# A change to a kernel

A Trainium2 kernel in raw Bass. Each change is traced through the code before it is run; then its result is given, and at the end why.

## The inputs

From the reference program:

~~~python
D_MODEL = 1024
BATCH = 1
SEQ = 512
DEPTH = 1
D_MIX = D_MODEL
N_GROUPS = 4
GROUP = D_MIX // N_GROUPS
HEAD_DIM = 64
LRU_BLOCKS = GROUP // HEAD_DIM
LRU_BLOCK_DIM = GROUP // LRU_BLOCKS
LRU_CONV = 4
LRU_C = 8.0
SC_CONV = 3
FOX_HEADS = GROUP // HEAD_DIM
NSA_HEADS = GROUP // HEAD_DIM
CMP_LEN = 32
CMP_STRIDE = 16
CMP_HIDDEN = 128
SLC_BLOCK = 64
SLC_TOPK = 16
WINDOW = 512
Q_BLOCK = 128
REL_BUCKETS = 32
REL_MAX_DIST = 128
D_FF = ((8 * D_MODEL // 3 + 255) // 256) * 256
NEG_INF = -1e30
BIG = 1e30
RMS_EPS = 1e-6
C_LRU_X = 0
C_LRU_G = C_LRU_X + GROUP
C_SC_B = C_LRU_G + GROUP
C_SC_C = C_SC_B + GROUP
C_SC_X = C_SC_C + GROUP
C_FOX_Q = C_SC_X + GROUP
C_FOX_K = C_FOX_Q + GROUP
C_FOX_V = C_FOX_K + GROUP
C_FOX_F = C_FOX_V + GROUP
C_NSA_Q = C_FOX_F + FOX_HEADS
C_NSA_KV = C_NSA_Q + GROUP
C_NSA_G = C_NSA_KV + 6 * HEAD_DIM
N_IN = C_NSA_G + 3 * NSA_HEADS
DEPTH_2 = 4
N_MIXERS = 3
GRID_W = 64
EPS = 1e-6
CONV_WIDTH = 31
NAT_HEADS = 16
NAT_MAX_KH = 8
NAT_KW = 16
def setup_inputs(seed=0):
    out = dict(first_inputs(seed))
    for name, value in second_inputs(seed + 1).items():
        if name != "x":
            out[name + "_2"] = value
    return out
def setup_inputs(seed=0):
    import zlib
    import numpy as np
    out = dict(_drawn_inputs(seed))
    spreads = {}
    factors = {'lru_b_gates': 8.0,
     'fox_f_bias': 27.944,
     'fox_qk_norm': 4.907,
     'nsa_qk_norm': 5.835,
     'nsa_gate_bias': 8.0,
     'norm_ffn': 3.622,
     'norm1_g_2': 2.846,
     'conv_b_in_2': 3.824,
     'conv_ln_g_2': 3.867,
     'conv_ln_b_2': 3.996,
     'nat_q_norm_g_2': 8.0,
     'nat_k_norm_g_2': 8.0,
     'nat_rpb_2': 50.414,
     'ret_gn_g_2': 26.617,
     'norm2_g_2': 5.169,
     'conv_dw_b_2': 3.264,
     'ffn_dw_b_2': 5.319}
    for name, (base, spread) in spreads.items():
        noise = np.random.default_rng([zlib.crc32(name.encode()), seed]).standard_normal(out[name].shape)
        drawn = base * np.exp(spread * noise) if base else spread * noise
        out[name] = __import__('jax').numpy.asarray(drawn.astype(out[name].dtype))
    for name, factor in factors.items():
        out[name] = (out[name] * factor).astype(out[name].dtype)
    return out
~~~

## The kernel

This version passes the check below. Parts that the changes do not touch are left out, as marked.

~~~python
import itertools
import math
from collections import deque
from contextlib import ExitStack
import numpy as np
import concourse.bass as bass
from concourse import mybir
T = 512
D = 1024
DC = 8
FFC = 22
EPS = 1e-6
# ... lines 13 to 15 left out
NRAW = 4
NSPLIT = 3
# ... lines 18 to 36 left out
    out, at = {}, 0
# ... lines 38 to 76 left out
    def __init__(self, aps, free=()):
        self.spare = deque((ap, free) for ap in aps)
    def get(self):
        return Slot(self, *self.spare.popleft())
class Slot:
    def __init__(self, ring, ap, free):
        self.ring, self.ap, self.free = ring, ap, free
# ... lines 84 to 88 left out
    def wait_ge(self, sem, value):
        if self.passed.get(id(sem), 0) < value:
            self.passed[id(sem)] = value
            self.e.wait_ge(sem, value)
class Count:
    def wait_ge(self, *a):
        return self
    def then_inc(self, *a):
        return self
# ... lines 98 to 102 left out
def build(nc, wst, xin, prm, cst, gatew, cmpw1, cmpw2, relm, natb, rope, dist, fgw, out):
# ... lines 104 to 107 left out
    MUL, ADD, SUB, MAX, MIN = ALU.mult, ALU.add, ALU.subtract, ALU.max, ALU.min
    AX = mybir.AxisListType.X
    with ExitStack() as ctx:
        def sb(name, shape, dt=f32):
# ... lines 112 to 119 left out
        RAW = sb("RAW", [128, NRAW, 1024])
        WH = sb("WH", [128, NSPLIT, 1024], f32r)
        WL = sb("WL", [128, NSPLIT, 1024], f32r)
        BI = sb("BI", [128, 4, ML])
# ... lines 124 to 135 left out
        TR, PR = sb("TR", [128, NTILE, T], f32r), sb("PR", [128, 2, 4, T], f32r)
# ... lines 137 to 142 left out
        first_in, fg_in = sem("first_in"), sem("fg_in")
# ... lines 144 to 146 left out
        dve_made, act_made, pool_made, pe_made = sem("dve_made"), sem("act_made"), sem("pool_made"), sem("pe_made")
        out_stored = sem("out_stored")
        counted, value = {}, {}
        def did(s, *events, by=1):
            n = counted.get(id(s), 0) + by
            counted[id(s)] = n
            for event in events:
                value[event] = (s, n)
            return s, by
        def at(event):
            return value.get(event, (None, 0)) if counted["dry"] else value[event]
# ... lines 158 to 181 left out
        def walk(steps):
            ids = itertools.count()
            def step(name, *args):
                i = next(ids)
                if name in steps:
                    steps[name](i, *args)
                return i
            tiles = Ring([TT[:, i, :] for i in range(NTILE)])
            rounded = {id(ap): TR[:, i, :] for i, (ap, _) in enumerate(tiles.spare)}
            pads = Ring([PD[:, i, :] for i in range(NPAD)])
            banks = Ring([p[:, :] for p in PSB])
            state = {"tile": 0, "loaded": 0, "split": 0, "small": 0, "beat": 0}
# ... lines 194 to 206 left out
            def split_block():
                if state["split"]:
                    load_block()
                step("split_block", state["split"])
                state["split"] += 1
            def take_tile():
                b, j = divmod(state["tile"], 8)
                if j == 0:
                    while state["split"] < min(b + (NSPLIT if b else 2), N_BLOCKS):
                        split_block()
                state["tile"] += 1
                return b, j, j == 7 or state["tile"] == N_TILES
# ... lines 219 to 224 stand in the diff
            load_block()
            for k in range(1, 8):
# ... lines 227 to 234 stand in the diff
            fetch(CST[:, 384:NCST], cst[:, 384:NCST], cst2_in, "cst2")
            for _ in range(NRAW - 3):
                load_block()
            for h in range(4):
                fetch(BI[:, h, :], relm[h, :, :], bias_in[h], ("rel_in", h))
            fetch(GW[:, :], gatew, gw_in, "gw")
            fetch(PRM[:, n1:NPRM], prm[:, n1:NPRM], prm2_in, "prm2")
            def later(fn, delay=3, first=False):
                due = state["tile"] + delay
                if not first:
                    bg.append((due, fn))
                    return
                n = len(soon)
                while n and soon[n - 1][0] > due:
                    n -= 1
                soon.insert(n, (due, fn))
# ... lines 251 to 316 left out
            def split_to(k, src, made, buf=None):
                i = step("split_to", k, src, made)
                if buf is not None:
                    buf.done((i, "lo"))
                return (HH[:, k, :], HL[:, k, :], (i, "lo"))
            def new_norm(name, first=0, by_col=False):
                return {"by_col": by_col, "gain": lambda k: pcol(name, first + k), "mv": [], "z": None}
            def norm_chunk(n, k, *x_made):
# ... lines 325 to 327 left out
                i = step("norm_chunk", k, n["by_col"], n["gain"](k), x_made, s.ap, s.free, n["sq"].ap, n.get("sum"))
                n["mv"].append((XH[:, k, :], XL[:, k, :], (i, "lo")))
# ... lines 330 to 334 left out
            def first_chunk(n, k):
                i = step("first_chunk", k, n["gain"](k), ("x", k))
                n["mv"].append((XH[:, k, :], XL[:, k, :], (i, "lo")))
# ... lines 338 to 367 left out
            def head_norm(buf, made, gain):
# ... lines 369 to 371 left out
                def go():
# ... lines 373 to 375 left out
                    j = step("head_gain", buf.ap, gain, bank.ap, (j, "rs"))
                    got.append((j, "hn"))
                    bank.done((j, "hn"))
                later(go, 5, first=True)
                return got
            def to_tokens(buf, made, dst):
# ... lines 382 to 388 left out
                later(go, first=True)
                return got
            def attend(units, every, beside={}):
# ... lines 392 to 440 left out
                def beat(n):
                    def f():
                        if 0 <= n - 3 < len(units):
                            values(n - 3)
                        if 0 <= n - 2 < len(units):
                            turn(n - 2)
                        if 0 <= n - 1 < len(units):
                            normalise(n - 1)
                        if n < len(units):
                            scores(n)
                        if n in beside:
                            beside[n]()
                    return f
                at0 = max(state["tile"] + 4, state["beat"])
                for n in range(len(units) + 3):
                    bg.append((at0 + every * n, beat(n)))
                state["beat"] = at0 + every * (len(units) + 3)
            step("set_eps")
            norm = new_norm("norm_mix")
            z, bank = tiles.get(), banks.get()
            cleared = step("clear", z.ap, ())
            i = step("warm", bank.ap, (), z.ap[:, 0:128], z.ap[:, 0:256], (cleared, "zero"), 5)
# ... lines 463 to 468 stand in the diff
                if k == 0:
                    step("split_first")
# ... lines 471 to 479 stand in the diff
            for h in range(2):
                later(lambda h=h: step("fg_mac", h, fw.ap, fb.ap, fb.free), 8 + 8 * h, first=True)
            fw.done("fg_mm")
            step("gain", G8[:, 0:1], pcol("fox_qk"), 0.125, "g8a", ())
            step("gain", G8[:, 1:2], pcol("nsa_qk"), 0.125, "g8b", ())
            n_mix = norm
            mixed = [None] * 8
            def out_norm(g, bufs, made):
                acc, s = tiles.get(), tiles.get()
                i = step("two_squares", acc.ap, acc.free, s.ap, s.free, bufs[0].ap, bufs[1].ap, made)
                s.done((i, "sum"))
                def go():
                    r = tiles.get()
                    q = rsqrt_of(r, acc, (i, "sum"), ones, 256)
                    def scale():
                        for c in range(2):
                            j = step("head_gain", bufs[c].ap, pcol("out_norm", 2 * g + c), r.ap, q)
                            mixed[OUT_ORDER.index(2 * g + c)] = split_to(2 * g + c, bufs[c].ap, (j, "hn"), bufs[c])
                        r.done((j, "hn"))
                    if g in (0, 2):
                        later(scale, 4, first=True)
                    else:
                        scale()
                later(go, {0: 8, 1: 8, 2: 6, 3: 3}[g], first=True)
            def lru_in(c, bank, made):
                pad, xc = pads.get(), tiles.get()
                step("clear", pad.ap[:, 0:3], pad.free)
# ... lines 507 to 511 left out
                if c == 1:
                    later(lru_gates, 8, first=True)
            def lru_gates():
# ... lines 515 to 523 left out
                for c, (xc, r, g, th, i) in enumerate(parts):
                    def roots(c=c, xc=xc, r=r, g=g, th=th, i=i):
# ... lines 526 to 532 left out
                        later(go, first=True)
                    later(roots, 2 + 4 * c, first=True)
            def lru_gate(c, bank, made):
# ... lines 536 to 544 left out
                later(go, first=True)
# ... lines 546 to 554 left out
                later(end, first=True)
# ... lines 556 to 561 left out
            def sc_x(c, bank, made):
                pad = pads.get()
                step("clear", pad.ap[:, 0:2], pad.free)
                z = scaled_in(bank.ap, bank, n_mix, made)
                cb = st["c", c][0]
                i = step("times_bank", pad.ap[:, 2:514], bank.ap, cb.ap, (z, st["c", c][1]))
                i = step("taps", bank.ap, (), bank.ap, pad.ap, (i, "m"), "sc_conv_w", c, 2, 3, 0.0)
                pad.done((i, "taps"))
                bb, b_made = st["b", c]
                i = step("times_bank", cb.ap, bank.ap, bb.ap, ((i, "taps"), b_made))
                bank.done((i, "m"))
                bb.done((i, "m"))
                st["yb", c] = (cb, (i, "m"))
                if c == 1:
# ... lines 576 to 583 stand in the diff
                    bank = banks.get()
                    i = step("forget", f.ap, z, bank.ap, bank.free, t.ap, t.free, fz.ap, (fz_clear, "zero"))
                    f.done((i, "mm"))
                    bank.done((i, "y"))
                    t.done((i, "f"))
                    st["gt"] = (i, "gt")
                    st["forget"] = (i, "f")
                def total():
                    bank, one = banks.get(), tiles.get()
                    i = step("forget_sum", fz.ap, st["forget"], bank.ap, bank.free, one.ap[c4], one.free, cbuf.ap[c4],
                             cbuf.free)
                    fz.done((i, "tr"))
                    for y in (bank, one):
                        y.done("cum")
                later(fold, 3, first=True)
                later(total, 10, first=True)
# ... lines 600 to 608 left out
            def fox(j, bank, made):
# ... lines 610 to 634 left out
                attend([dict(q=q.ap, k=[k.ap, k.ap], made=(qt, kt), u=u, W=128 * (u + 1), extra=(extra, cum_made),
# ... lines 636 to 639 left out
            def nsa_kv(j, bank, made):
                b = tiles.get()
                z = scaled(b.ap, bank, n_mix, made, b.free)
                if j == 0:
# ... lines 644 to 646 left out
                        def f():
                            s = blk[l0 // 8]
                            i = step("cmp_block", l0, b.ap, z, s.ap, s.free)
                            laid[l0] = (i, "blk")
                            if l0 == 24:
                                b.done((i, "blk"))
                        return f
                    def product(l0):
                        def f():
                            if l0 == 0:
                                st["cb"] = banks.get()
                            bk = st["cb"]
                            i = step("cmp_product", l0, bk.ap, bk.free, blk[l0 // 8].ap, laid[l0])
                            if l0 < 24:
                                return
                            hid = tiles.get()
                            j = step("cmp_gelu", hid.ap, hid.free, bk.ap, (i, "mm"))
                            bk.done((j, "f"))
                            st["hid"] = (hid, (j, "f"))
                            for s in blk:
                                s.done((i, "mm"))
                            for k in range(8):
                                fetch(X[:, k, :], xin[k, :, :], x_in[k], ("x_back", k), (i, "mm"))
# ... lines 670 to 690 left out
                    for l0 in range(0, 32, 8):
                        later(block(l0), 2 + l0 // 2, first=True)
                    for l0 in range(0, 32, 8):
                        later(product(l0), 22 + l0 // 8)
                    later(go, 28)
                elif j == 1:
# ... lines 697 to 699 left out
                    def swap():
                        for p in range(2):
                            fetch(half(other.ap, 1 - p), half(b.ap, p), swap_in, "swapped", got[0], *other.free)
                    later(swap, 7, first=True)
# ... lines 704 to 706 left out
            def nsa_q(c, bank, made):
# ... lines 708 to 755 left out
                for u in (3, 2, 1, 0):
                    for br in range(2):
                        units.append(dict(
                            q=b.ap, k=[kb.ap, other.ap] if br == 0 else [other.ap, kb.ap], made=(qt, kt, swapped), u=u,
                            W=128 * (u + 1), extra=None, bias=[causal(BI[:, 2 * c + p, :], u) for p in range(2)],
                            bias_made=(("rel_in", 2 * c), ("rel_in", 2 * c + 1)),
                            gate=lambda u=u, br=br: [GT[:, u, n:n + 1] for n in (4 + 4 * br + 2 * c, 5 + 4 * br + 2 * c)],
                            gate_made=lambda: (st["gt"],),
                            v=lambda j, br=br: [vt.ap[:, 128 * j + 64 * br:128 * j + 64 * br + 64]] * 2, v_made=(vtok,),
                            ob=out, start=(u, br) == (3, 0), stop=False, after=after if (u, br) == (0, 1) else None))
                attend(units, (4, 3)[c], {1: cmp_scores, 4: cmp_soft, 6: cmp_turn, 10: cmp_values})
            MIX = ([(fox, j) for j in range(6)] + [(nsa_kv, j) for j in range(3)]
                   + [(nsa_q, 0), (nsa_q, 1)] + [(lru_in, 0), (lru_in, 1), (lru_gate, 0), (lru_gate, 1)]
# ... lines 769 to 777 stand in the diff
            norm_end(norm)
            def residual(nxt, x_back=False):
                def evac(m, bank, made):
                    x_made = add_x(bank, m, made, *((("x_back", m),) if x_back else ()))
                    if nxt is not None:
                        norm_chunk(nxt, m, x_made)
                return evac
            def ffn(norm, nxt, layer, final=False):
                hid = {}
                cur = {}
                def pair(m, b, made):
# ... lines 789 to 791 left out
                    else:
# ... lines 793 to 795 left out
                        hid[m // 2] = split_to(m // 2, b.ap, (i, "m"), b)
# ... lines 797 to 799 left out
                def conv(m, bank, made, off):
                    ch = (off + m // 2) + (22 if m % 2 == 0 else 0)
                    pad = pads.get()
                    step("clear", pad.ap[:, 0:1], pad.free)
                    step("clear", pad.ap[:, 513:514], ())
# ... lines 805 to 812 left out
                    else:
# ... lines 814 to 816 left out
                        hid[m // 2] = split_to(m // 2, b.ap, (j, "m"), b)
                fn = plain if layer is None else conv
                for n, (a, b) in enumerate(FF_PARTS):
                    hid.clear()
# ... lines 821 to 827 left out
                    if final:
                        def end(m, bank, made):
                            x_made = add_x(bank, m, made)
                            fetch(out[m, :, :], X[:, m, :], out_stored, ("out", m), x_made)
# ... lines 832 to 834 left out
            step("gain", G8[:, 2:3], pcol("nat_q"), 0.125, "g8c", ("prm2",))
# ... lines 836 to 846 left out
            def conv_layer(norm, nxt, ci, bias_free):
# ... lines 848 to 858 left out
                def pool_taps(ch, a, b):
                    j0 = taps_pe(ch["c"])
                    for n in range(a, b):
                        s = stage.get()
                        before = ch["first"].ap if n == 1 else ch["po"].ap
                        i = step("pool_tap", s.ap, (ch["u"], *s.free, *ch["po"].free), ch["pad"].ap[:, j0 + n:j0 + n + T],
# ... lines 865 to 881 left out
                def finish(ch):
# ... lines 883 to 897 left out
                    if c == 0:
                        later(pivot, 13, first=True)
                        later(pivot_sum, 20, first=True)
                        cur["four"] = banks.get()
                        return
                    if c == 1:
                        for k in range(2):
                            o, made = outs[k]
                            outs[k] = (o, (step("less_pivot", o.ap, cur["four"].ap, made, ("pivot_sum", ci)), "o"))
                            later(lambda k=k: square(k), 13, first=True)
                    elif c < 7:
                        later(lambda: square(c), 4 if c == 5 else 13, first=True)
                    if c in (1, 3, 5):
                        later(lambda: add_four(c - 1), 13 if c == 5 else 20, first=True)
# ... lines 912 to 948 left out
                def evac(m, bank, made):
                    c = m // 2
                    n_four = 4 * FOURS[c]
                    if m % 2 == 0:
# ... lines 953 to 959 left out
                        later(gate, 3, first=True)
# ... lines 961 to 966 left out
                    step("clear", pad.ap[:, 0:15], pad.free)
                    step("clear", pad.ap[:, 527:542], ())
# ... lines 969 to 975 left out
                    ch = cur["ch"] = dict(c=c, pad=pad, u=(i, "u"), own=banks.get(), acc=banks.get(), po=stage.get(),
# ... lines 977 to 980 left out
                    for x in range(4):
                        rows = pad.ap[32 * x:32 * x + 32, 0:width]
                        shifts = bass.AP(rows.tensor, rows.offset, [rows.ap[0], [1, 4], [1, width]])
                        if c == 7 and x > 1:
                            step("fetch_act", four.ap[:, x, 0:width], shifts, fours_in2, ("fours2", ci), (ch["u"], *four.free))
                            continue
                        fetch(four.ap[:, x, 0:width], shifts, fours_in, fours, ch["u"], *four.free)
# ... lines 988 to 1000 left out
                    later(pe_taps, 14, first=True)
# ... lines 1002 to 1015 left out
                split_block()
# ... lines 1017 to 1038 left out
                for k, (o, _) in enumerate(outs):
# ... lines 1040 to 1047 left out
                    y.done((i, "lo"))
                    mv.append((HH[:, k, :], HL[:, k, :], (i, "lo")))
# ... lines 1050 to 1054 left out
            def nat_layer(norm, nxt, bias_free):
                mv = [None] * 8
                cur = {}
                slot_free = [bias_free] * 4
# ... lines 1059 to 1061 left out
                def start():
# ... lines 1063 to 1068 left out
                    later(turn, 6, first=True)
                def to_values(t, bank, made):
# ... lines 1071 to 1079 left out
                    fetch(s.ap[0:64, :], above.ap[64:128, :], shift_in, event, above_made, *s.free)
                    fetch(s.ap[64:128, :], below.ap[0:64, :], shift_in, event, below_made)
                    cur["v1"].append(s)
                def evac(m, bank, made):
# ... lines 1084 to 1086 left out
                    if kind == 0:
                        for h in (2 * c, 2 * c + 1):
                            fetch(BI[:, h % 4, 0:3 * NKEY], natb[h, :, :], bias_in[h % 4], ("nat_in", h),
                                  *slot_free[h % 4])
# ... lines 1091 to 1098 left out
                    def scores(n):
                        us = (2 * n, 2 * n + 1)
                        pair = banks.get(), banks.get()
                        ss = spread.get(), spread.get()
                        mx, nm, sm, rc = small(4), small(4), small(4), small(4)
                        bias = [[BI[:, (2 * c + p) % 4, NKEY * x:NKEY * x + NKEY] for p in range(2)]
                                for x in ((0, 1), (1, 2))[n]]
                        i = step("nat_scores", q.ap, k.ap, (qt[0], kt[0]), us, [x.ap for x in pair],
                                 [y for x in pair for y in x.free], [s.ap for s in ss], [y for s in ss for y in s.free],
                                 bias, 2 * c, mx, nm, sm)
                        for p in range(2):
                            pair[p].done((i, "max", 1, p))
                        st["max"] = (i, "max", 1, 1)
# ... lines 1112 to 1117 stand in the diff
                        i = step("nat_normalise", [s.ap for s in ss], sm, rc, made)
                        flight[n] = (ss, i)
                    def turn(n):
                        ss, i0 = flight[n]
                        bks, slots = (banks.get(), banks.get()), (turned.get(), turned.get())
                        i = step("nat_turn", [s.ap for s in ss], i0, [x.ap for x in slots],
                                 [y for x in slots for y in x.free], [x.ap for x in bks], [y for x in bks for y in x.free])
                        for m in range(2):
                            ss[m].done((i, "tr", m))
                            bks[m].done((i, "pt", m))
                        flight[n] = (slots, i)
                    def values(n):
                        if n == 0:
                            cur["ob"] = banks.get()
                        slots, i0 = flight.pop(n)
                        ob = cur["ob"]
                        at_head = [128 * (c % 4) + 64 * p for p in range(2)]
                        v = [[[x.ap[:, y:y + 64] for x in blocks[u]] for y in at_head]
                             for u in (2 * n, 2 * n + 1)]
                        i = step("nat_values", ob.ap, 2 * n, v, [x.ap for x in slots], i0,
                                 (*v_made, *(ob.free if n == 0 else ())))
                        for m in range(2):
# ... lines 1140 to 1147 stand in the diff
                        pt_free[0] = pt_free[1] = ((i, "pv"),)
                        y = tiles.get()
                        i = step("copy_out", y.ap.rearrange("p (r c) -> p r c", c=64),
                                 ob.ap.rearrange("p (c r) -> p r c", r=8), ((i, "pv"), *y.free))
                        ob.done((i, "y"))
                        mv[c] = split_to(c, y.ap, (i, "y"), y)
                    def beat(n):
                        def f():
                            if 0 <= n - 3 < 2:
                                values(n - 3)
                            if 0 <= n - 2 < 2:
                                turn(n - 2)
                            if 0 <= n - 1 < 2:
                                normalise(n - 1)
                            if n < 2:
# ... lines 1163 to 1172 stand in the diff
                norm_end(norm)
                i = step("ret_gains", *(small(8) for _ in range(6)))
                st["lg"] = (i, "lg")
                linear(mv, 8, residual(nxt), wide=WIDE, late=7)
                return (st["max"],)
            def ret_layer(norm, nxt, bias_free):
                fetch(cosv, rope[0, :, :], bias_in[1], "cos", *bias_free)
                fetch(sinv, rope[1, :, :], bias_in[2], "sin", *bias_free)
                fetch(dv, dist, bias_in[3], "dist", *bias_free)
# ... lines 1182 to 1184 left out
                def start():
# ... lines 1186 to 1193 left out
                    later(turn, 8)
                def head(h):
# ... lines 1196 to 1199 left out
                    later(decay, 20)
                    def halves():
                        hi, lo = tiles.get(), tiles.get()
                        return hi, lo, rounded[id(hi.ap)], rounded[id(lo.ap)], (*hi.free, *lo.free)
# ... lines 1204 to 1219 left out
                    def scores(j):
                        def f():
                            bank = banks.get()
                            i = step("ret_scores", j, [x[2:4] for x in qk], cur["qk"], bank.ap, bank.free,
                                     (st["dm"], *pt_free[0], *pt_free[1]))
                            bank.done((i, "lo"))
                            if j == 3:
                                cur["p"] = (i, "lo")
                                dm_free[0] = ((i, "p"),)
                                for hi, lo, *_ in qk:
                                    hi.done((i, "mm"))
                                    lo.done((i, "mm"))
                        return f
                    def to_values(t, bank, made):
                        hi, lo, *parts = halves()
                        i = step("to_values", *parts, bank.ap, rt[:, t:t + 1], (made, st["rt"]))
                        bank.done((i, "lo"))
                        vts.append((hi, lo, parts, (i, "lo")))
                    def values(u):
# ... lines 1239 to 1242 left out
                        if u == 3:
                            pt_free[0] = pt_free[1] = ((i, "mm"),)
                            for hi, lo, *_ in vts:
                                hi.done((i, "mm"))
                                lo.done((i, "mm"))
# ... lines 1248 to 1254 left out
                    def beat(u):
                        def f():
                            if u == 0:
                                cur["mv"], cur["rs"] = small(8), small(4)
                            if u < 4:
                                values(u)
                            if u > 0:
                                centre(u - 1)
                        return f
# ... lines 1264 to 1270 left out
                    def finish(c):
                        def f():
                            bank = banks.get()
                            os = [cur["o", u] for u in range(4)]
                            g, g_made = gs[c]
                            i = step("ret_out", c, [o.ap for o, _ in os], os[3][1], bank.ap, bank.free, g.ap, g_made,
                                     pcol("ret_gn", 4 * h + c))
                            bank.done((i, "m"))
                            mvs[4 * (h % 2) + c] = split_to(4 * (h % 2) + c, g.ap, (i, "m"), g)
                            if c == 3:
                                for o, _ in os:
                                    o.done((i, "tr"))
                        return f
                    linear(norm["mv"], 4, rotate, mid=start if h == 0 else None, pace=1)
                    for j in range(4):
                        later(scores(j), 10 + 4 * j)
                    by_tokens(norm["mv"], to_values)
                    for u in range(5):
                        later(beat(u), 6 + 4 * u)
                    linear(norm["mv"], 4, gate, pace=1)
                    later(silus, 0 if h == 3 else 2)
                    for c in range(4):
                        later(finish(c), (64 if h == 2 else 0) + 4 + 2 * c)
# ... lines 1294 to 1312 left out
        def tensor(e):
            w = Waits(e)
            def mac(i, o, after, first, last, b, j, h, l, events):
                wh, wl = (x[:, b % NSPLIT, 128 * j:128 * j + 128] for x in (WH, WL))
                for event in after:
                    w.wait_ge(*at(event))
                w.wait_ge(*at("lo_first" if b == 0 and j < 4 else ("lo", b)))
# ... lines 1320 to 1324 left out
            def mac_tokens(i, o, after, first, last, b, j, t, h, l, events):
                wh, wl = (x[:, b % NSPLIT, 128 * j:128 * j + 512] for x in (WH, WL))
# ... lines 1327 to 1329 left out
                w.wait_ge(*at(("lo", b)))
# ... lines 1331 to 1365 left out
            def pair_turn(i, sp, n, made, tp, bank_free, parts, slot_free):
# ... lines 1367 to 1392 left out
            def nat_turn(i, ss, i0, slots, slot_free, bks, bank_free):
# ... lines 1394 to 1418 left out
            def fg_mac(i, h, fw, o, o_free):
# ... lines 1420 to 1423 left out
                for x in range(4):
                    k = 4 * h + x
                    w.wait_ge(*at(("x", k)))
                    t = e.matmul(o[32 * x:32 * x + 32, :], fw[:, 32 * k:32 * k + 32], X[:, k, :], start=h == 0, stop=h == 1)
                t.then_inc(*did(pe_made, *(("fg_mm",) if h else ())))
            def forget(i, f, z, bank, bank_free, t, t_free, fz, cleared):
# ... lines 1430 to 1437 left out
            def forget_sum(i, fz, made, bank, bank_free, one, one_free, cbuf, free):
# ... lines 1439 to 1441 left out
                for u in range(4):
                    t = e.transpose(bank[c4, 128 * u:128 * u + 128], fz[:, 68 * u:68 * u + 68], ident)
# ... lines 1444 to 1567 left out
            def ret_out(i, c, os, made, bank, bank_free, g, g_made, gain):
# ... lines 1569 to 1574 left out
            walk(dict(
# ... lines 1576 to 1580 left out
        def scalar(e):
# ... lines 1582 to 1588 left out
            def fetch_act(i, dst, src, s, event, after):
# ... lines 1590 to 1592 left out
            def split_first(i):
                w.wait_ge(*at("raw_first"))
                e.activation(WH[:, 0, 0:512], RAW[:, 0, 0:512], ACT.Copy).then_inc(*did(hi_made, "hi_first"))
            def split_block(i, b):
                w.wait_ge(*at(("raw", b)))
                if b >= NSPLIT:
                    w.wait_ge(*at(("used", b - NSPLIT)))
                if b == 0:
                    e.activation(WH[:, 0, 512:1024], RAW[:, 0, 512:1024], ACT.Copy).then_inc(*did(hi_made, ("hi", 0)))
                    return
                e.activation(WH[:, b % NSPLIT, :], RAW[:, b % NRAW, :], ACT.Copy).then_inc(*did(hi_made, ("hi", b)))
            def split_to(i, k, src, made):
                w.wait_ge(*at(made))
                e.activation(HH[:, k, :], src, ACT.Copy).then_inc(*did(act_made, (i, "hi")))
            def norm_chunk(i, k, by_col, gain, x_made, s, s_free, sq, total):
# ... lines 1608 to 1613 left out
            def first_chunk(i, k, gain, x_in):
                w.wait_ge(*at("prm"))
                w.wait_ge(*at(x_in))
                e.activation(XH[:, k, :], X[:, k, :], ACT.Copy, scale=gain).then_inc(*did(act_made, (i, "hi")))
# ... lines 1618 to 1654 left out
            def pair_turn(i, sp, n, made, tp, bank_free, parts, slot_free):
                for event in slot_free:
# ... lines 1657 to 1668 left out
            def nat_turn(i, ss, i0, slots, slot_free, bks, bank_free):
                for event in slot_free:
# ... lines 1671 to 1732 left out
            def forget(i, f, z, bank, bank_free, t, t_free, fz, cleared):
# ... lines 1734 to 1781 left out
            def pool_tap(i, s, after, src, gain, bias, po, first, po_made):
                for event in after:
                    w.wait_ge(*at(event))
                if bias is None:
                    t = e.activation(s, src, ACT.Copy, scale=gain)
                else:
                    t = e.activation(s, src, ACT.Identity, scale=gain, bias=bias)
# ... lines 1789 to 1811 left out
            def ln_out(i, k, o, made, y, y_free, gain, bias):
# ... lines 1813 to 1816 left out
                e.activation(y, o, ACT.Silu, scale=gain, bias=bias).then_inc(*did(act_made, (i, "silu")))
                w.wait_ge(*at((i, "silu")))
                e.activation(HH[:, k, :], y, ACT.Copy).then_inc(*did(act_made, (i, "hi")))
# ... lines 1820 to 1828 left out
            def rotate_2(i, bank1, bank2, c, a, free, made, i0, pair):
                for n, (hi, lo, hi_free) in enumerate(pair):
# ... lines 1831 to 1833 left out
                    e.activation(hi, (bank1, bank2)[n], ACT.Copy).then_inc(*did(act_made, (i, ("hi1", "hi2")[n])))
            def ret_scores(i, j, qk, qk_made, bank, bank_free, after):
                w.wait_ge(*at((i, "p")))
                e.activation(PR[:, 0, j, :], bank, ACT.Copy).then_inc(*did(act_made, (i, "hi")))
            def to_values(i, hi, lo, free, bank, rt, after):
                for event in (*free, *after):
                    w.wait_ge(*at(event))
                e.activation(hi, bank, ACT.Copy, scale=rt).then_inc(*did(act_made, (i, "hi")))
# ... lines 1842 to 1847 left out
            walk(dict(
                fetch_act=fetch_act, split_first=split_first, split_block=split_block, first_chunk=first_chunk,
                first_square=first_square, split_to=split_to, norm_chunk=norm_chunk, rsqrt=rsqrt, square=square,
# ... lines 1851 to 1853 left out
                cmp_scores=cmp_scores, cmp_turn=cmp_turn, diagonals=diagonals, pool_tap=pool_tap,
                tables=tables, pivot=pivot, pick=pick, mean_square=mean_square, ln_rsqrt=ln_rsqrt, ln_out=ln_out, ret_gains=ret_gains, decay=decay,
                rotate_2=rotate_2, ret_scores=ret_scores, to_values=to_values, ret_values=ret_values))
        def vector(e):
            w = Waits(e)
            def set_eps(i):
                e.memset(eps, EPS).then_inc(*did(dve_made, "eps"))
            def gain(i, o, src, factor, event, after):
# ... lines 1862 to 1864 left out
            def clear(i, o, free):
# ... lines 1866 to 1868 left out
            def norm_chunk(i, k, by_col, gain, x_made, s, s_free, sq, total):
# ... lines 1870 to 1872 left out
                for event in x_made:
                    w.wait_ge(*at(event))
                e.tensor_scalar(xh, x, gain, None, MUL).then_inc(*did(dve_made, (i, "hi")))
                w.wait_ge(*at((i, "hi")))
                e.scalar_tensor_tensor(xl, x, gain, xh.bitcast(f32), MUL, SUB).then_inc(*did(dve_made, (i, "lo")))
                if k:
                    w.wait_ge(*at((i, "sq")))
                    w.wait_ge(*at(total))
                    e.tensor_tensor(sq, sq, s, ADD).then_inc(*did(dve_made, (i, "sum")))
            def split_first(i):
# ... lines 1883 to 1888 stand in the diff
                    *did(dve_made, (i, "lo")))
            def first_square(i, k, s, s_free, bank, sq, total):
                if k:
                    w.wait_ge(*at((i, "sq")))
                    w.wait_ge(*at(total))
                    e.tensor_tensor(sq if k == 7 else bank, bank, s, ADD).then_inc(*did(dve_made, (i, "sum")))
            def add_x(i, m, bank, made):
                for event in made:
                    w.wait_ge(*at(event))
# ... lines 1898 to 1906 left out
            def head_gain(i, b, gain, r, r_made):
                w.wait_ge(*at(r_made))
                e.scalar_tensor_tensor(b, b, gain, r, MUL, MUL).then_inc(*did(dve_made, (i, "hn")))
# ... lines 1910 to 1974 left out
            def decay_gains(i):
# ... lines 1976 to 1980 left out
                e.tensor_scalar(c_w, c_u, 1.0, 1e-30, SUB, ADD).then_inc(*did(dve_made, "lru_w"))
# ... lines 1982 to 2005 left out
            def lru_scan(i, xc, r, g, th, j):
                w.wait_ge(*at((j, "l2")))
                e.tensor_tensor(th, th, xc, SUB).then_inc(*did(dve_made, (i, "less")))
# ... lines 2009 to 2012 left out
            def forget(i, f, z, bank, bank_free, t, t_free, fz, cleared):
# ... lines 2014 to 2029 left out
                e.tensor_scalar(wt, u, 1.0, 1e-30, SUB, ADD).then_inc(*did(dve_made, (i, "w")))
# ... lines 2031 to 2047 left out
                parts = fz[:, 0:272].rearrange("p (u c) -> p u c", u=4)
                e.tensor_tensor(parts[:, :, 0:4], four(l, 0, 4), four(low, 0, 4), SUB).then_inc(
                    *did(dve_made, (i, "f0")))
                e.tensor_tensor(parts[:, :, 64:68], four(l, 0, 4), four(low, 0, 4), SUB).then_inc(
                    *did(dve_made, (i, "f")))
            def forget_sum(i, fz, made, bank, bank_free, one, one_free, cbuf, free):
# ... lines 2054 to 2093 left out
            def cmp_scores(i, c, q, made, sc, sc_free, b0, b0_free, b1, b1_free, mx):
# ... lines 2095 to 2109 left out
                e.tensor_tensor(pr, pr, mx.unsqueeze(2).to_broadcast([128, 8, 31]), SUB).then_inc(
# ... lines 2111 to 2175 left out
            def ln_rsqrt(i, var, t, rs, squares):
                w.wait_ge(*at((rs, "t")))
                w.wait_ge(*at(squares))
                e.scalar_tensor_tensor(var, var, 1.0 / D, t, MUL, SUB).then_inc(*did(dve_made, (rs, "v")))
# ... lines 2180 to 2187 left out
            def ln_out(i, k, o, made, y, y_free, gain, bias):
                w.wait_ge(*at((i, "hi")))
                e.tensor_tensor(HL[:, k, :], y, HH[:, k, :].bitcast(f32), SUB).then_inc(*did(dve_made, (i, "lo")))
            def ret_gains(i, e_, u, l, w_, lg, nl):
# ... lines 2192 to 2194 left out
                e.tensor_scalar(w_, u, 1.0, 1e-30, SUB, ADD).then_inc(*did(dve_made, (i, "w")))
# ... lines 2196 to 2235 left out
            def rotate_2(i, bank1, bank2, c, a, free, made, i0, pair):
# ... lines 2237 to 2243 left out
                e.tensor_tensor(bank1, bank1, a, SUB).then_inc(*did(dve_made, (i, "x1")))
                w.wait_ge(*at((i, "x2c")))
                e.tensor_tensor(bank2, bank2, c, ADD).then_inc(*did(dve_made, (i, "x2")))
                for n, (hi, lo, _) in enumerate(pair):
                    w.wait_ge(*at((i, ("hi1", "hi2")[n])))
                    e.tensor_tensor(lo, (bank1, bank2)[n], hi.bitcast(f32), SUB).then_inc(
                        *did(dve_made, (i, ("lo1", "lo2")[n])))
            def ret_scores(i, j, qk, qk_made, bank, bank_free, after):
# ... lines 2252 to 2256 left out
                w.wait_ge(*at((i, "hi")))
                e.tensor_tensor(PR[:, 1, j, :], bank, PR[:, 0, j, :].bitcast(f32), SUB).then_inc(
                    *did(dve_made, (i, "lo")))
            def to_values(i, hi, lo, free, bank, rt, after):
                w.wait_ge(*at((i, "hi")))
                e.scalar_tensor_tensor(lo, bank, rt, hi.bitcast(f32), MUL, SUB).then_inc(*did(dve_made, (i, "lo")))
            def ret_values(i, u, v, made, bank, bank_free, s6, mv, rs):
                w.wait_ge(*at((i, "mm")))
                e.bn_stats(s6, bank).then_inc(*did(dve_made, (i, "six")))
                w.wait_ge(*at((i, "six")))
                e.bn_aggr(mv, s6).then_inc(*did(dve_made, (i, "stats")))
            def ret_centre(i, o, bank, mean, rs, after):
                for event in after:
                    w.wait_ge(*at(event))
                e.tensor_scalar(o, bank, mean, rs, SUB, MUL).then_inc(*did(dve_made, (i, "o")))
            def ret_out(i, c, os, made, bank, bank_free, g, g_made, gain):
                w.wait_ge(*at(g_made))
# ... lines 2274 to 2280 stand in the diff
                times=times, times_bank=times_bank, decay_gains=decay_gains, lru_roots=lru_roots, lru_scan=lru_scan,
                forget=forget, forget_sum=forget_sum, copy_out=copy_out,
                cmp_block=cmp_block, cmp_kv=cmp_kv, cmp_norm=cmp_norm, cmp_scores=cmp_scores, cmp_soft=cmp_soft,
                ffn_taps=ffn_taps, gated=gated, dve_taps=dve_taps, join=join, join_last=join_last, less_pivot=less_pivot, ln_rsqrt=ln_rsqrt, center=center, ln_scale=ln_scale,
                ln_out=ln_out, ret_gains=ret_gains, decay=decay,
                rope_scale=rope_scale, rs_tokens=rs_tokens, rotate_1=rotate_1, rotate_2=rotate_2,
                ret_scores=ret_scores, to_values=to_values, ret_values=ret_values, ret_centre=ret_centre, ret_out=ret_out))
# ... lines 2288 to 2293 stand in the diff
                                    SUB).then_inc(*did(lo_made, ("lo", 0)))
                    return
                e.tensor_tensor(WL[:, b % NSPLIT, :], RAW[:, b % NRAW, :], WH[:, b % NSPLIT, :].bitcast(f32),
                                SUB).then_inc(*did(lo_made, ("lo", b)))
            def split_to(i, k, src, made):
                w.wait_ge(*at((i, "hi")))
                e.tensor_tensor(HL[:, k, :], src, HH[:, k, :].bitcast(f32), SUB).then_inc(*did(pool_made, (i, "lo")))
            def pool_tap(i, s, after, src, gain, bias, po, first, po_made):
                if first is not None:
                    w.wait_ge(*at((i, "t")))
# ... lines 2304 to 2316 stand in the diff
                for x in after:
                    w.wait_ge(*at(x))
                e.dma_start(dst, src).then_inc(*did(s, event, by=16))
            def load_block(i, b):
                if b >= NRAW:
                    w.wait_ge(*at(("lo", b - NRAW)))
                    if b == NRAW:
                        w.wait_ge(*at("lo_first"))
                n = 512 if b == 0 else 0
                e.dma_start(RAW[:, b % NRAW, n:1024], wst[b, :, n:1024]).then_inc(
# ... lines 2327 to 2330 left out
            walk(dict(fetch=fetch, load_block=load_block, hold_loads=hold_loads))
# ... lines 2332 to 2335 left out
        counted.clear()
# ... lines 2337 to 2376 left out
def kernel(**inp):
# ... lines 2378 to 2391 left out
    fgw = np.zeros((8, 128, 32), f32)
    fgw[:, :, 0:4] = w_in[:, 2048:2052].reshape(8, 128, 4)
    fgw[:, :, 4:16] = w_in[:, 2692:2704].reshape(8, 128, 12)
# ... lines 2395 to 2433 left out
    at = 0
# ... lines 2435 to 2495 left out
    row, col = np.arange(128) % 8, np.arange(128) // 8
# ... lines 2497 to 2500 left out
        first = np.clip(qc - 8, 0, 48)
# ... lines 2502 to 2505 left out
    arrays = {
        "wst": wst, "xin": np.ascontiguousarray(g["x"][0].T).reshape(8, 128, T), "prm": prm, "cst": cst,
        "gatew": gatew.reshape(128, 512), "cmpw1": cmpw1, "cmpw2": cmpw2, "relm": relm, "natb": natb,
        "rope": rope, "dist": rdist, "fgw": np.ascontiguousarray(fgw.transpose(1, 0, 2)).reshape(128, 256),
# ... lines 2510 to 2516 left out
~~~

## The check

Each version is built for the chip and then run in the instruction-level simulator with its race detector on. The run must end, and the outputs must be finite and agree with the reference within bounds. A version can fail by a data race, a semaphore race, a deadlock, NaN or inf, wrong values, a read of memory that it has not written, or a refusal by the build. The simulator fills memory that was never written with NaN and refuses most reads of bytes that still belong to an earlier tile.

## Change 1, to the kernel above

~~~diff
--- before.py
+++ after.py
@@ -219,6 +219,8 @@
             def fetch(dst, src, s, event, *after):
                 step("fetch", dst, src, s, event, after)
             step("fetch_act", PRM[:, 0:n1], prm[:, 0:n1], prm_in, "prm", ())
+            fw = tiles.get()
+            step("fetch_act", fw.ap[:, 0:256], fgw, fg_in, "fg_in", ())
             step("tables")
             fetch(X[:, 0, :], xin[0, :, :], x_in[0], ("x", 0))
             fetch(RAW[:, 0, 0:512], wst[0, :, 0:512], first_in, "raw_first")
@@ -227,8 +229,6 @@
                 fetch(X[:, k, :], xin[k, :, :], x_in[k], ("x", k))
                 if k == 4:
                     load_block()
-            fw = tiles.get()
-            fetch(fw.ap[:, 0:256], fgw, fg_in, "fg_in")
             load_block()
             fetch(CST[:, 0:384], cst[:, 0:384], cst_in, "cst")
             fetch(W2[:, :], cmpw2, w2_in, "w2")
@@ -463,6 +463,7 @@
             bank.done((i, "mm"))
             z.done((i, "mm"))
             total = banks.get()
+            step("fg_gain", fw.ap[:, 0:256])
             norm["sq"] = tiles.get()
             for k in range(8):
                 first_chunk(norm, k)
@@ -471,9 +472,8 @@
                 if k in (1, 3):
                     split_block()
                 first_square(norm, k, total)
-                if k == 1:
-                    step("fg_gain", fw.ap[:, 0:256])
             total.done(norm["sum"])
+            step("hold_pool", norm["mv"][7][2])
             split_block()
             fetch(W1, cmpw1, w1_in, "w1", norm["sum"], norm["mv"][7][2], "fg_mm")
             fb = banks.get()
@@ -576,8 +576,8 @@
                     out_norm(1, [st["yb", 0][0], cb], [st["yb", 0][1], (i, "m")])
             def fg():
                 f, t, fz = (tiles.get() for _ in range(3))
+                fz_clear = step("clear", fz.ap[:, 0:272], fz.free)
                 z = scaled(f.ap, fb, n_mix, "fg_mm", f.free)
-                fz_clear = step("clear", fz.ap[:, 0:272], fz.free)
                 cbuf = tiles.get()
                 st["cum"] = (cbuf, "cum")
                 def fold():
@@ -769,9 +769,9 @@
                    + [(f, c) for c in range(2) for f in (sc_b, sc_c, sc_x)])
             def mix_evac(m, bank, made):
                 f, arg = MIX[m]
-                f(arg, bank, made)
                 if m == 0:
                     fg()
+                f(arg, bank, made)
                 if m == 5:
                     step("decay_gains")
             linear(norm["mv"], 21, mix_evac, mid=lambda: norm_stats(norm), pace=1, wide=2, late=8, room=4)
@@ -1112,6 +1112,8 @@
                         if n == 1:
                             q.done(st["max"])
                             k.done(st["max"])
+                            for h in (2 * c, 2 * c + 1):
+                                slot_free[h % 4] = (st["max"],)
                         flight[n] = (ss, sm, rc, (i, "exp"))
                     def normalise(n):
                         ss, sm, rc, made = flight[n]
@@ -1140,8 +1142,6 @@
                             slots[m].done((i, "pv"))
                         if n == 0:
                             return
-                        for h in (2 * c, 2 * c + 1):
-                            slot_free[h % 4] = (st["max"],)
                         if c % 4 == 3:
                             for x in (*v0, *v1):
                                 x.done((i, "pv"))
@@ -1163,10 +1163,10 @@
                                 scores(n)
                         return f
                     for n in range(5):
-                        later(beat(n), 9 + 3 * n)
+                        later(beat(n), 9 + 4 * n)
                 for half in range(2):
                     if half == 0:
-                        later(start, 8, first=True)
+                        later(start, 20, first=True)
                     cur.update(half=half, v0=[], v1=[])
                     by_tokens(norm["mv"], to_values)
                     linear(norm["mv"], 8, evac, pace=1, room=4)
@@ -1883,6 +1883,11 @@
                 w.wait_ge(*at("hi_first"))
                 e.tensor_tensor(WL[:, 0, 0:512], RAW[:, 0, 0:512], WH[:, 0, 0:512].bitcast(f32), SUB).then_inc(
                     *did(dve_made, "lo_first"))
+            def split_block(i, b):
+                if b == 1:
+                    w.wait_ge(*at(("hi", 1)))
+                    e.tensor_tensor(WL[:, 1, :], RAW[:, 1, :], WH[:, 1, :].bitcast(f32), SUB).then_inc(
+                        *did(dve_made, ("lo", 1)))
             def first_chunk(i, k, gain, x_in):
                 w.wait_ge(*at((i, "hi")))
                 e.scalar_tensor_tensor(XL[:, k, :], X[:, k, :], gain, XH[:, k, :].bitcast(f32), MUL, SUB).then_inc(
@@ -2274,7 +2279,7 @@
                 w.wait_ge(*at((i, "tr")))
                 e.scalar_tensor_tensor(g, bank, gain, g, MUL, MUL).then_inc(*did(dve_made, (i, "m")))
             walk(dict(
-                set_eps=set_eps, gain=gain, clear=clear, norm_chunk=norm_chunk, split_first=split_first,
+                set_eps=set_eps, gain=gain, clear=clear, norm_chunk=norm_chunk, split_first=split_first, split_block=split_block,
                 first_chunk=first_chunk, first_square=first_square, add_x=add_x, scaled=scaled,
                 head_gain=head_gain, nat_tokens=nat_tokens, pair_scores=pair_scores, pair_normalise=pair_normalise, nat_scores=nat_scores, nat_normalise=nat_normalise,
                 two_squares=two_squares, taps=taps,
@@ -2288,6 +2293,8 @@
         def gpsimd(e):
             w = Waits(e)
             def split_block(i, b):
+                if b == 1:
+                    return
                 w.wait_ge(*at(("hi", b)))
                 if b == 0:
                     e.tensor_tensor(WL[:, 0, 512:1024], RAW[:, 0, 512:1024], WH[:, 0, 512:1024].bitcast(f32),
@@ -2304,13 +2311,15 @@
                     if po_made is not None:
                         w.wait_ge(*at(po_made))
                     e.tensor_tensor(po, first, s, ADD).then_inc(*did(pool_made, (i, "add")))
+            def hold_pool(i, rounded):
+                w.wait_ge(*at(rounded))
             def fg_gain(i, fw):
                 w.wait_ge(*at("prm"))
                 w.wait_ge(*at("fg_in"))
                 gain = PRM[:, POFF["norm_mix"]:POFF["norm_mix"] + 8].unsqueeze(2).to_broadcast([128, 8, 32])
                 parts = fw.rearrange("p (k c) -> p k c", k=8)
                 e.tensor_tensor(parts, parts, gain, MUL).then_inc(*did(pool_made, "fg_w"))
-            walk(dict(split_block=split_block, split_to=split_to, pool_tap=pool_tap, fg_gain=fg_gain))
+            walk(dict(split_block=split_block, split_to=split_to, pool_tap=pool_tap, fg_gain=fg_gain, hold_pool=hold_pool))
         def sync(e):
             w = Waits(e)
             def fetch(i, dst, src, s, event, after):
~~~

### Trace

1. The hunks in order.
   - Prologue: `fw` and its load move from `fetch` (sync queue) to `fetch_act` (ACT queue), semaphore `fg_in`, ahead of `tables`.
   - `fg_gain` (Pool) moves from after `first_square` at k = 1 to before the k loop. A new Pool step `hold_pool` waits on the "lo" event of chunk 7.
   - `fg`: `clear` of `fz` now precedes `scaled`.
   - `mix_evac`: at m = 0 `fg()` precedes `f(arg, bank, made)`.
   - `nat_layer`: `slot_free` is set in `scores(1)` instead of `values(1)`; beats are spaced 4 tiles instead of 3; `start` is due at 20 instead of 8.
   - Vector gains `split_block` for b = 1, writing `WL[:, 1, :]` and counting `("lo", 1)` on `dve_made`. Pool returns early for b = 1 and gets `hold_pool`.

2. Load of `fw`. The first `tiles.get()` moves up, but no other printed `get` lies between the old and new places, so it takes the same fresh tile with `free=()`. An empty `after` is right. The event is still "fg_in", `by=16` in the sync form; the inside of `fetch_act` is left out, but the PRM load uses the same signature. `fg_in` has only this one DMA, so two transfers cannot share its count. A DMA on the ACT queue is ordinary HWDGE.

3. `fg_gain`. It waits on "prm" and "fg_in" before multiplying `fw` by the gain, so both inputs have landed. Could Pool stall the rest by starting here? Its two events come from the first ACT-queue loads, neither with any predecessor, so the stall ends. `fg_mac` reads `fw` much later. Its opening lines are left out and not altered; the event "fg_w" keeps its name.

4. `split_block(1)`. Steps run: k = 0 `split_first`, k = 1 `split_block` b = 0, k = 3 b = 1, after the loop b = 2. Vector waits `("hi", 1)`, which ACT produces after `("raw", 1)`. Block 1 is loaded in the prologue after X[4], with no wait on sync since 1 < NRAW. So Vector's wait is met without anything from later in its own stream.
   Operands: `WL[:, 1, :]`, `RAW[:, 1, :]` and `WH[:, 1, :].bitcast(f32)`, all SBUF and all at partition 0. This is the arithmetic Pool did; the dtypes match `split_first` on the same engine. Slot numbers: 1 % NSPLIT = 1 and 1 % NRAW = 1.

5. Who relies on `("lo", 1)` being on `lo_made`? Waits go through `at(...)`, which returns the recorded pair, now `(dve_made, n)`. Tensor's `w.wait_ge(*at(("lo", b)))` follows it. Sync's load of block 5 waits `("lo", 1)`, so RAW slot 1 is not overwritten early. On `lo_made` block 2 becomes count 2 instead of 3, consistently, because `did` counts each increment. Does a `lo_made` wait now skip block 1? Each block has its own wait and `Waits.passed` is keyed by semaphore, so none is elided wrongly.

6. Reuse of `WL` slot 1 now crosses engines: Vector writes b = 1, Pool writes b = 4. ACT's `split_block(4)` waits `("used", 1)`, and Pool waits `("hi", 4)`. The matmuls that yield "used" waited on `("lo", 1)`. That chain orders the two writes.

7. `hold_pool`. The event is the third item of `norm["mv"][7]`, `(i, "lo")`, incremented on `dve_made` in `first_chunk`. The step follows the loop, so index 7 exists. Is there a cycle? Vector needs ACT's "hi" of chunk 7 and, earlier, `("hi", 1)` from ACT. ACT's `split_block` 0 and 1 need RAW loads 0 and 1 only. Sync waits for `("lo", 0)` at block 4, and Pool makes that at b = 0, ahead of the hold. Nothing before chunk 7 needs Pool's b = 2 output. The hold therefore releases.

8. `fg`, `clear` first. `clear` takes `fz.free` and returns `fz_clear`, still passed to `forget`. `scaled` writes `f`, a different tile. The swap touches no dependency.

9. `mix_evac`, m = 0. Now Vector waits "fg_mm" before draining the bank of output 0. Could Tensor need that bank, or a tile from fox(0), before it issues `fg_mac(1)`? The macs are queued with delays 8 and 16 and `first=True`, before `linear` begins. With `wide=2` outputs 0 and 1 finish at 16 tiles, and what `late=8` does is not printed. `fg_mac` waits on `("x", k)` and a few omitted lines, and on nothing in fox(0) among printed lines. For a cycle, a Tensor step that waits on fox(0) would have to lie before `fg_mac(1)`; fox(0)'s follow-up work is queued only at or after the evacuation, near tile 16, with later due times. A queue due at 16 is reached first. The `linear` body being left out keeps a small doubt.
   Ring use: the set of tiles taken in this callback is the same, only in another order. `st["cum"]` is set earlier, harmless for later readers. `fold` due +3 and `total` due +10 are inserted by due time.

10. `slot_free`. The event `st["max"] = (i, "max", 1, 1)` is set in the lines just above, and it is the same event as before. It is the last max of the second scores step; Vector's bias reads precede it. Reader: the `natb` fetch at kind 0 for c + 2, into the same `h % 4`. With 8 tiles per output and two kinds per c, that comes about 32 tiles after kind 0 of c. `scores(1)` is due about 8 + 9 + 4 = 21, so the new event is recorded first. Had it stayed in `values(1)`, due at 8 + 9 + 16 = 33, the fetch would see an old event; the move closes exactly that.

11. Beats of spacing 4: offsets 9, 13, 17, 21, 25, and the next c starts 16 later, at 25. `bg` is appended in order, so c's `values(1)` precedes the next `scores(0)`. `cur["ob"]` is reused in sequence. Do the `v0`/`v1` tiles free before the second half's `to_values` takes more? c = 3 ends at +25, and one half of token values covers 512 columns by 8 chunks, 32 tiles. Both numbers fit. `mv[7]` is ready at about +25 too; the `late=7` rule that covers it is omitted.

12. `start` at 20, then `turn` 6 later, 26. The token evacuation that uses its result comes after about 32 tiles, if the four token tiles advance together; `by_tokens` is not printed. 26 is below 32, so the result is named before the reader's step.

13. Weighing. No printed line yields an unordered access, a lost event or a cycle. The riskiest new access is Vector's write of `WL[:, 1, :]`, closed by `w.wait_ge(*at(("lo", b)))` in Tensor and by the `("used", b - NSPLIT)` wait in ACT. The remaining doubt is scheduling in `linear` and `by_tokens`. The forecast is that it passes.

Verdict before the run: it passes the check (chance of passing: 77 in 100).

### Result

The version passed the check. It also gave the right result on a Trainium2 chip.

## Why change 1 passed

A near version failed with a data race:

~~~text
RaceCondition: Single-core race (core 0)
WRITE(BI) without proper synchronization with prior op READ(BI) which is DVE instruction #1030, but this WRITE is only synchronized with DVE instructions through #1024. The current op is SDMA packets on HWDGE queue of SP (qSPDynamicHW) engines 0,1,2,3,4,5,6,7,8,9,10,11,12,13,14,15 (#268 on engine 0).
[cut]
~~~

From that version to this one:

~~~diff
--- before.py
+++ after.py
@@ -1113,4 +1113,6 @@
                             q.done(st["max"])
                             k.done(st["max"])
+                            for h in (2 * c, 2 * c + 1):
+                                slot_free[h % 4] = (st["max"],)
                         flight[n] = (ss, sm, rc, (i, "exp"))
                     def normalise(n):
@@ -1141,6 +1143,4 @@
                         if n == 0:
                             return
-                        for h in (2 * c, 2 * c + 1):
-                            slot_free[h % 4] = (st["max"],)
                         if c % 4 == 3:
                             for x in (*v0, *v1):
~~~

The easiest place to break was the reuse of `BI` in `nat_layer`. The fetch of `natb` for head `h` overwrites `BI[:, h % 4, ...]` and waits only on `slot_free[h % 4]`, so that entry must already name the last DVE read of the slot when the fetch is issued.

The same slots return at `c + 2`. At 8 tiles an output and two kinds per `c`, that is about 32 tiles after kind 0 of `c`. With `9 + 4 * n`, `values(1)` runs in beat 4, due at about 8 + 25 = 33, too late. `scores(1)` runs in beat 1, due at about 8 + 13 = 21. Setting `slot_free[h % 4] = (st["max"],)` there records the event first. With the old `9 + 3 * n`, `values(1)` fell at 8 + 21 = 29, which protected the passing kernel.

The near version left the assignment in `values`. Its message fits: a write of `BI` on the SP queue, ordered with DVE only through #1024, while the read is #1030. The message does not name the step, so the pair is likely this fetch and a bias read in `nat_scores`. The rule comes from the code: `fetch` waits only on the events passed to it.

The trace in hindsight. Step 10 decided it: it names the reader, slot and due times, and 21, 32 and 33 recount correctly from the printed delays, at 8 tiles an output. It also foretold the near version's race: "the fetch would see an old event". Step 13 ranks the `WL[:, 1, :]` write as riskiest, while the near version's run points to `BI`; the lines it cites for `WL` do hold. The order of work in step 9 and the fit of token tiles in steps 11 and 12 rested on the unprinted `linear`, `by_tokens` and `start`. The pass settles those doubts for this schedule in the simulator, and the right result was also obtained on the chip.

To carry over. When a change stretches the spacing of delayed steps, recount for each reused buffer whether the step that records its release event still runs before the step that issues the overwrite; record the release beside the last read if it does not.
